# A change to a kernel

A Trainium2 kernel in raw Bass. Each change is traced through the code before it is run; then its result is given, and at the end why.

## The inputs

From the reference program:

~~~python
D_MODEL = 1024
BATCH = 1
SEQ = 128
DEPTH = 4
DEC_BATCH = 1
DEC_SEQ = 128
PAST_LEN = 128
GRID_W = 64
N_MIXERS = 4
N_LAYERS_FOURIER = (DEPTH + 3) // 4
N_LAYERS_NA = (DEPTH + 2) // 4
N_LAYERS_GMLP = (DEPTH + 1) // 4
N_LAYERS_SSD = DEPTH // 4
N_MOD = 6
EPS = 1e-6
NEG_INF = -1e30
FNET_GROUPS = 8
FNET_GROUP_DIM = D_MODEL // FNET_GROUPS
NA_HEADS = 16
NA_HEAD_DIM = D_MODEL // NA_HEADS
NA_WIN_ROWS_MAX = 8
NA_WIN_COLS = 16
NA_COL_BLOCK = 16
NA_COL_BAND = NA_COL_BLOCK + NA_WIN_COLS
CTX_Q_BLOCK = 128
GMLP_CHUNK = 128
GMLP_DFF = 2 * D_MODEL
GMLP_GROUPS = 8
GMLP_GROUP_DIM = GMLP_DFF // GMLP_GROUPS
SSD_D_INNER = 2 * D_MODEL
SSD_HEAD_DIM = 64
SSD_HEADS = SSD_D_INNER // SSD_HEAD_DIM
SSD_GROUPS = 8
SSD_STATE = 128
SSD_CONV = 4
SSD_CHUNK = 128
SSD_CONV_DIM = SSD_D_INNER + 2 * SSD_GROUPS * SSD_STATE
SSD_PROJ = SSD_D_INNER + SSD_CONV_DIM + 2 * SSD_HEADS
MOE_GROUPS = 4
MOE_EXPERTS_PER_GROUP = 4
MOE_EXPERTS = MOE_GROUPS * MOE_EXPERTS_PER_GROUP
~~~

## The kernel

This version passes the check below. Parts that the changes do not touch are left out, as marked.

~~~python
import numpy as np
import concourse.bass as bass
from concourse import mybir
from contextlib import ExitStack
FP32 = mybir.dt.float32
ALU = mybir.AluOpType
ACT = mybir.ActivationFunctionType
AX = mybir.AxisListType
P = 128
D = 1024
DC = D // P
S = 2
# ... lines 13 to 15 left out
RING = 4
SLOT_COLS = 512
# ... lines 18 to 22 left out
FF = 512
# ... lines 24 to 26 left out
HPG = 4
# ... lines 28 to 31 left out
CAP = 64
SLOTS = 2 * CAP
LOGITS = 32
PAIRS = E // 2
# ... lines 36 to 38 left out
ROUND_COLS = NMOD * D // ROUNDS
QUARTERS = 4
def ada_names(l, rounds=range(ROUNDS)):
    return [f"A{l}.{r}.{q}" for r in rounds for q in range(QUARTERS)]
V_FIRST = (4, 5, 6, 7, 0, 1, 2, 3)
def late_ada(n):
    rest = ada_names(n, (1, 2))
    if n == 1:
        return [], {0: rest[0:2], 1: rest[2:4]}
    return rest[:3], {0: rest[3:4], 1: rest[4:6], 2: rest[6:8]}
EVICTED = {1: {1: (1, 1)}, 2: {0: (2, 1), 2: (2, 2)}, 3: {0: (3, 1), 2: (3, 2)}}
TURNED = {1: {2: (1, 1)}, 2: {1: (2, 1), 3: (2, 2)}, 3: {1: (3, 1), 3: (3, 2)}}
def mixed(n, mains, lead=()):
    head, after = late_ada(n)
    out = list(head) + list(lead)
    for j, m in enumerate(mains):
        out += [m] + after.get(j, [])
    return out
MIX = [
    ada_names(0, (0, 1)) + ["O0"] + ada_names(0, (2,)) + ["O1"],
    ada_names(1, (0,)) + mixed(1, [f"Q{j}" for j in range(6)]) + ada_names(1, (2,)) + ["O0", "O1"] + ada_names(2, (0,)),
    mixed(2, [f"I{j}" for j in V_FIRST]) + ["O2", "O1", "O3", "O0"] + ada_names(3, (0,)),
    mixed(3, [f"X{j}" for j in range(8)], ["DT"]) + [f"Z{j}" for j in range(4)] + [f"O{j}" for j in range(4)],
]
MOE = []
for _x in range(PAIRS):
    MOE += [f"G{_x}.0", f"G{_x}.1", f"U{_x}.0", f"U{_x}.1"]
    if _x:
        MOE += [f"D{_x - 1}.0", f"D{_x - 1}.1"]
MOE += [f"D{PAIRS - 1}.0", f"D{PAIRS - 1}.1"]
# ... lines 69 to 75 stand in the diff
        first = ["U1.0", "G0.0", "G0.1", "U0.0", "U0.1", "U1.1", "G1.1", "G1.0"]
        return ada_names(0, (0,)) + ["O0", "O1"] + ada_names(0, (1, 2)) + first + MOE[8:]
    if n == 1:
        return MIX[1][:-4] + ["A2.0.0", "A2.0.1"] + first[:2] + ["A2.0.2", "A2.0.3"] + first[2:] + MOE[8:]
    if n == 2:
        return MIX[2][:-8] + ["O0", "O2", "O3", "O1"] + MIX[2][-4:-3] + first[:2] + MIX[2][-3:] + first[2:] + MOE[8:]
    return MIX[n] + first + MOE[8:]
ISSUE = [AT[_n, _w] for _n in range(DEPTH) for _w in issued(_n)]
assert sorted(ISSUE) == list(range(len(LOADS)))
GATED, TURNS, ROOMS = RING + 2, RING + 3, RING + 4
def places():
    room, before, use = [None] * len(LOADS), [None] * len(LOADS), [0] * len(LOADS)
    last, uses = {}, [0] * ROOMS
    for n in range(DEPTH):
        turn = None
        for w in issued(n):
            k = AT[n, w]
            if "." in w and w[0] in "GUD":
                if w == "G0.0":
                    turn = sorted(range(RING), key=lambda b: last[b]) + [TURNS, GATED, RING, RING + 1]
                b = turn[(k - AT[n, "G0.0"]) % ROOMS] if turn else RING + int(w[-1])
            elif n == 0 and w[0] == "O":
                b = RING + int(w[1])
            else:
                b = min(range(RING), key=lambda r: last.get(r, -1))
            room[k], before[k], use[k] = b, last.get(b), uses[b]
            last[b] = k
            uses[b] += 1
    return room, before, use
ROOM, BEFORE, USE = places()
FIRST_IN = {(b, n): min((i for i, k in enumerate(ISSUE) if ROOM[k] == b and LOADS[k][0] == n), default=None)
            for b in range(RING, ROOMS) for n in range(DEPTH)}
VECS = [("g1", DEPTH * DC), ("g2", DEPTH * DC), ("ada_b", DEPTH * NMOD * DC), ("cond", DC * S),
        ("gv", GDFF // P), ("gn", 2 * D // P), ("conv_w", 4 * XBC // P), ("conv_b", XBC // P)]
# ... lines 110 to 116 left out
def build(nc, a, o):
    ctx = ExitStack()
    with ctx:
        def sb(name, shape):
            return ctx.enter_context(nc.sbuf_tensor(name, shape, FP32))
        def sem(name):
            return ctx.enter_context(nc.semaphore(name))
        ring = sb("ring", [P, RING, DC * SLOT_COLS])
        hid = sb("hid", [P, S, D])
        xn = sb("xn", [P, S, D])
        at = sb("at", [P, DC, T])
        gate = sb("gate", [P, 2, S, D])
        acc = sb("acc", [P, S, D])
# ... lines 130 to 133 left out
        adarow = sb("adarow", [P, SLOT_COLS])
        gaterow = sb("gaterow", [P, SLOT_COLS])
# ... lines 136 to 143 left out
        outtmp = sb("outtmp", [P, 2, SLOT_COLS])
# ... lines 145 to 152 left out
        of_late = ctx.enter_context(nc.sbuf_tensor("of_late", [P, 2, CAP], mybir.dt.int32))
# ... lines 154 to 162 left out
        def carve(at0, *shape):
# ... lines 164 to 168 left out
            elif len(shape) == 3:
# ... lines 170 to 175 left out
        ysb = carve(2304, 1, D)
        ygated = [ysb, carve(4352, 1, D)]
        sgl = carve(3328, 1, FF)
        actv = carve(3840, 1, FF)
        actT = carve(4352, 2, FF // P, P)
        squares = [carve(10240, 1, D), carve(4352, 1, D)]
        vactT = adarow[:, :].rearrange("p (c n) -> p c n", c=FF // P)
        finalg = carve(0, 1, D)
        routers = carve(3072, 1, DEPTH * (DC + 1) * NR)
        rooms = [ring[:, i, :] for i in range(RING)] + [arena[:, 7424:11520], arena[:, 11520:15616]]
# ... lines 186 to 189 left out
        vtok = carve(4096, S, D)
        kcT = carve(6144, DC, P)
        vctx = carve(7168, 1, D)
# ... lines 193 to 215 left out
        zs = carve(8192, S, 2 * D)
# ... lines 217 to 233 left out
        gate_rows = nc.dram_tensor("gate_rows", (DEPTH, 2, S, D), FP32, kind="Internal").ap()
        psum = ctx.enter_context(nc.psum_tensor("psum", [P, 8, 512], FP32))
        ps = [psum[:, i, :] for i in range(8)]
        def bank(i, *shape):
# ... lines 238 to 240 left out
            elif len(shape) == 3:
# ... lines 242 to 248 left out
        def slot(k):
            return rooms[ROOM[k]].rearrange("p (c n) -> p c n", c=DC)
        spill_w = [gate[:, 0, :, :].rearrange("p s n -> p (s n)"), acc[:, :, :].rearrange("p s n -> p (s n)")]
        def slot_rows(k):
            return rooms[ROOM[k]].rearrange("p (c n) -> p c n", c=2)
        def slot_half(k, c, h):
            if ROOM[k] == GATED:
                half = spill_w[h]
            elif ROOM[k] == TURNS:
                half = (arena[:, 5376:7424], at[:, :, :].rearrange("p c t -> p (c t)"))[h]
            else:
                half = rooms[ROOM[k]][:, h * 2048:(h + 1) * 2048]
            return half.rearrange("p (c n) -> p c n", c=c)
        full = [sem(f"ring_full{i}") for i in range(ROOMS)]
        slot_done = sem("slot_done")
        vecs_in, mats_in, consts_in = sem("vecs_in"), sem("mats_in"), sem("consts_in")
        small_in = {i: sem(f"small_in{i}") for i in (1, 2, 3)}
        cond_ready = sem("cond_ready")
        x_in = sem("x_in")
        condp_zero = sem("condp_zero")
        bias_mm, bias_ev = sem("bias_mm"), sem("bias_ev")
        ada_mm, ada_ev = sem("ada_mm"), sem("ada_ev")
        turn_mm, mod_ready = sem("turn_mm"), sem("mod_ready")
        finalg_in = sem("finalg_in")
        gsc_ready = sem("gsc_ready")
        gate_saved, gate_in = sem("gate_saved"), sem("gate_in")
        sq_done, var_ready, rstd_ready, xn_ready = sem("sq_done"), sem("var_ready"), sem("rstd_ready"), sem("xn_ready")
        tr_mm, at_act, at_dve = sem("tr_mm"), sem("at_act"), sem("at_dve")
        o_mm, h_ready = sem("o_mm"), sem("h_ready")
        fold_ready, routers_ready = sem("fold_ready"), sem("routers_ready")
        parts_mm, parts_ev, route_mm = sem("parts_mm"), sem("parts_ev"), sem("route_mm")
        rexp = sem("router_exp_ready")
        rexp_in = sem("router_exp_in")
        tok_mm, tok_ev = sem("tok_mm"), sem("tok_ev")
        sel_ready, pos_mm, ov_known = sem("sel_ready"), sem("pos_mm"), sem("ov_known")
        count_mm, posr_ready, first_w = sem("count_mm"), sem("posr_ready"), sem("first_weights_ready")
        onehot_ready, gt_mm, gt_ev = sem("onehot_ready"), sem("gt_mm"), sem("gt_ev")
# ... lines 286 to 291 stand in the diff
        v_xt, v_at = sem("v_xt"), sem("v_at")
        dve_chain, pool_chain = sem("dve_chain"), sem("pool_chain")
        f1_mm, f1_ev, f2_mm, ft_ready = sem("f1_mm"), sem("f1_ev"), sem("f2_mm"), sem("ft_ready")
        qk_mm, qk_ev, v_mm, v_ev = sem("qk_mm"), sem("qk_ev"), sem("v_mm"), sem("v_ev")
        kt_mm, kt_ev = sem("ktok_mm"), sem("ktok_ev")
        s_mm, nm_ready, e_ready, p_ready = sem("scores_mm"), sem("nmax_ready"), sem("exp_ready"), sem("prob_ready")
        t_mm, pt_ready, av_mm, ot_ready = sem("probT_mm"), sem("probT_ready"), sem("av_mm"), sem("oT_ready")
        m_mm, m_ev = sem("gmlp_mm"), sem("gmlp_ev")
        vsq, vvar, vrstd, vn_ready = sem("v_sq"), sem("v_var"), sem("v_rstd"), sem("vn_ready")
        sp_mm, sp_ev = sem("spatial_mm"), sem("gated_ready")
        wsum_ready, rsum_ready = sem("block_sum_ready"), sem("rows_sum_ready")
        cross_mm, cross_ev = sem("cross_mm"), sem("cross_kept")
        x_mm, x_b, x_cv, x_act = sem("xbc_mm"), sem("xbc_tap"), sem("xbc_conv"), sem("xbc_ready")
        dt_exp, dt_ln = sem("dt_exp"), sem("dt_ln")
        dt_abs, a_exp = sem("dt_abs"), sem("a_exp")
        adt_ready, cum_mm, edec_ready = sem("adt_ready"), sem("cum_mm"), sem("edec_ready")
        z_mm, z_ev = sem("z_mm"), sem("z_ev")
        xt_mm, xt_ev = sem("xtok_mm"), sem("xtok_ev")
        own_ready, cb_masked, mixw_ready = sem("own_ready"), sem("cb_masked"), sem("mixw_ready")
        acs_ready, acs_saved, acs_in = sem("acs_ready"), sem("acs_saved"), [sem("acs_in_even"), sem("acs_in_odd")]
        seg_ready, dec_ready, m_ready = sem("seg_ready"), sem("decay_ready"), sem("mix_ready")
        cbw_ready = sem("cbw_ready")
        dtx_ready, yg_mm, y_done = sem("dtx_ready"), sem("yg_mm"), sem("y_done")
        off_ev = sem("off_ev")
        st_out = [sem("states_out_even"), sem("states_out_odd")]
        h0_in = [sem("h0_in_even"), sem("h0_in_odd")]
        ysq, yvar, yrstd, yt_mm, yt_ev = sem("y_sq"), sem("y_var"), sem("y_rstd"), sem("yT_mm"), sem("yT_ready")
# ... lines 319 to 321 left out
        def row_bank(x, i):
            return {LAST - 1: (4, 5, 0, 1), LAST: (2, 3, 4, 5)}.get(x, (6, 7, 1, 2))[i]
        def block_of(w, rows0, cols):
            return w[rows0:rows0 + D, cols].rearrange("(c p) n -> p c n", p=P)
        ctx.enter_context(nc.allow_non_contiguous_dma("small constants, weight blocks by rows"))
        block = ctx.enter_context(nc.Block())
        @block.sync
        def _(sp):
            def room_free(k):
                n = LOADS[k][0]
                if BEFORE[k] is not None:
                    sp.wait_ge(slot_done, BEFORE[k] + 1)
                if ROOM[k] >= RING and ISSUE[FIRST_IN[ROOM[k], n]] == k:
                    if ROOM[k] == GATED:
                        sp.wait_ge(h_ready, 8 * n + 4)
                    elif ROOM[k] == TURNS:
                        sp.wait_ge(tok_mm, 4 * (n + 1))
                    elif n == 1:
                        sp.wait_ge(ot_ready, S * DC)
                    elif n == 2:
                        sp.wait_ge(sp_ev, SG)
                        if ROOM[k] == RING + 1:
                            sp.wait_ge(cross_mm, 1)
                    elif n == 3:
                        sp.wait_ge(yt_mm, S * SG)
                        sp.wait_ge(ysq, S)
            def load(k, dst, src):
                room_free(k)
                sp.dma_start(dst, src).then_inc(full[ROOM[k]], 16)
            def dense_of(n, w):
                kind, j = w[0], int(w[1:]) if w != "DT" else 0
                if kind == "O":
                    if n == 0:
                        return block_of(a["fnet_w_o"][0], 0, slice(j * SLOT_COLS, (j + 1) * SLOT_COLS))
                    if n == 1:
                        return block_of(a["na_w_o"][0], 0, slice(j * SLOT_COLS, (j + 1) * SLOT_COLS))
                    w_out = a["gmlp_w_out"] if n == 2 else a["ssd_w_out"]
                    return block_of(w_out[0], j % 2 * D, slice(j // 2 * SLOT_COLS, (j // 2 + 1) * SLOT_COLS))
                src, j = {"Q": (a["na_w_qkv"], j), "I": (a["gmlp_w_in"], j), "X": (a["ssd_w_in"], 4 + j), "Z": (a["ssd_w_in"], j)}[kind]
                return block_of(src[0], 0, slice(j * SLOT_COLS, (j + 1) * SLOT_COLS))
            sp.dma_start(vecs[:, :], a["vecs"]).then_inc(vecs_in, 16)
            for k in ISSUE:
                n, w = LOADS[k]
                l = LAYERS[n]
                if k == 1:
                    sp.dma_start(mats[:, :, :], a["mats"]).then_inc(mats_in, 16)
                if k == AT[0, "A0.2.0"]:
                    sp.dma_start(routers[:, 0, 0:128], a["wgr"].rearrange("p l c e -> p (l c e)")).then_inc(consts_in, 16)
                    sp.dma_start(routers[:, 0, 128:640], a["wer"].rearrange("p l c e -> p (l c e)")).then_inc(consts_in, 16)
                    sp.dma_start(routers[:, 0, 640:656], a["moe_b_gr"].rearrange("l e -> (l e)").partition_broadcast(P)).then_inc(consts_in, 16)
                    sp.dma_start(routers[:, 0, 656:720], a["moe_b_er"].rearrange("l e -> (l e)").partition_broadcast(P)).then_inc(consts_in, 16)
                if k == 2:
                    sp.dma_start(hid[:, 0, :], a["x_prompt"][0]).then_inc(x_in, 16)
                    sp.dma_start(hid[:, 1, :], a["x_sample"][0]).then_inc(x_in, 16)
                if "." not in w:
                    if w == "DT":
                        load(k, slot(k)[:, :, 0:64], block_of(a["ssd_w_in"][0], 0, slice(2 * D + XBC, 2 * D + XBC + 64)))
                    else:
                        load(k, slot(k), dense_of(n, w))
                elif w[0] == "A":
                    la, r, q = (int(x) for x in w[1:].split("."))
                    rows = a["ada_w"][la].rearrange("(c p) n -> p c n", p=P)
                    load(k, slot_rows(k), rows[:, 2 * q:2 * q + 2, r * ROUND_COLS:(r + 1) * ROUND_COLS])
                else:
# ... lines 386 to 392 stand in the diff
                        room_free(k)
                        for h in range(2):
                            sp.dma_start(slot_half(k, c, h), rows[:, x + PAIRS * e, c * h:c * h + c, :]).then_inc(full[ROOM[k]], 16)
                    else:
                        load(k, rooms[ROOM[k]].rearrange("p (c n) -> p c n", c=2 * c), rows[:, x + PAIRS * e, :, :])
                if w == f"D{LAST}.1":
                    sp.wait_ge(ov_known, n + 1)
                    flag = sp.value_load(ovi[0:1, 0:1], min_val=0, max_val=1)
                    with sp.If(flag > 0):
                        sp.wait_ge(v_go, 1 * n + 1)
                        with sp.Fori(0, E) as e:
                            for q, wn in enumerate(("moe_w_gate", "moe_w_up", "moe_w_down")):
                                if q == 0:
                                    sp.wait_ge(v_y, e * 2 + (33 * n + 1))
                                else:
                                    sp.wait_ge(v_gu, e * 2 + (33 * n + 1 + q))
                                rows = a[wn][l].rearrange("e (p c) n -> e p c n" if q < 2 else "e (c p) n -> e p c n", p=P)[bass.ds(e, 1)]
                                for h in range(2):
                                    c = 4 if q < 2 else 2
                                    dst = spill_w[h].rearrange("p (c n) -> p c n", c=c)
                                    src = rows[:, :, c * h:c * h + c, :].rearrange("o p c n -> p (o c) n")
                                    sp.dma_start(dst, src).then_inc(v_w, 16)
                    with sp.Else():
                        sp.sem_inc(v_w, 96 * E)
            for s in range(S):
                for h in range(2):
                    cols = slice(h * 512, (h + 1) * 512)
                    sp.wait_ge(fin_ready, 2 * s + h + 1)
                    sp.dma_start(o["y_prompt" if s == 0 else "y_sample"][0][:, cols], xn[:, s, cols]).then_inc(fin_out, 16)
            sp.wait_ge(fin_out, 32 * S)
        @block.gpsimd
        def _(pool):
# ... lines 425 to 438 left out
            for n, l in enumerate(LAYERS):
# ... lines 440 to 463 left out
                if l == 3:
# ... lines 465 to 472 left out
                    def spread_rows(u):
                        s, g = divmod(u, SG)
# ... lines 475 to 483 left out
                    for u in range(S * SG):
                        s, g = divmod(u, SG)
# ... lines 486 to 519 left out
            pool.wait_ge(slot_done, AT[DEPTH - 1, f"U{LAST}.1"] + 1)
# ... lines 521 to 527 left out
        def _(pe):
            def arrive(k):
                pe.wait_ge(full[ROOM[k]], (32 if ROOM[k] in (GATED, TURNS) else 16) * (USE[k] + 1))
# ... lines 531 to 535 left out
            def dense_tok(k, s, dst, src=at, c0=0, nk=DC, start=True, stop=True, cols=SLOT_COLS, wc0=0):
# ... lines 537 to 540 left out
            def y_turned(u):
                s, g = divmod(u, SG)
# ... lines 543 to 549 left out
            def map_part(n, s, j, kk, src, halves):
                k = AT[n, f"O{j * halves + kk}"]
                arrive(k)
# ... lines 553 to 555 left out
                if s:
                    last.then_inc(slot_done, 1)
                elif kk == halves - 1:
                    last.then_inc(o_mm, 1)
            def cross_map(n):
                def product(rows, cols, b, c0=0, c1=DC):
                    for c in range(c0, c1):
                        last = nc.tensor.matmul(ps[b][:, :], rows[:, c, :], cols(c), start=(c == 0), stop=(c == DC - 1))
# ... lines 564 to 567 left out
                product(half_of(0, 0), block(2), 4).then_inc(slot_done, 1)
                pe.wait_ge(sp_ev, SG - 1)
                pe.wait_ge(rsum_ready, 1)
                product(rows_10, lambda c: top_sum[:, c * SLOT_COLS:(c + 1) * SLOT_COLS], 2).then_inc(cross_mm, 1)
                arrive(AT[n, "O3"])
# ... lines 573 to 575 left out
                product(half_of(1, 1), block(1), 6).then_inc(slot_done, 1)
                pe.wait_ge(rsum_ready, 3)
                pe.wait_ge(wsum_ready, 5)
                product(rows_d, block(3), 7).then_inc(slot_done, 1)
                pe.wait_ge(rsum_ready, 4)
                product(rows_12, lambda c: low_sum[c // 4][:, c % 4 * SLOT_COLS:(c % 4 + 1) * SLOT_COLS], 1).then_inc(cross_mm, 1)
                arrive(AT[n, "O0"])
# ... lines 583 to 585 left out
                product(rows_1, block(0), 3, 6, DC).then_inc(slot_done, 1)
            def first_map():
# ... lines 588 to 601 left out
                last.then_inc(slot_done, 1)
            def scan_map(n, s, j, q):
                k = AT[n, f"O{2 * j + q // 2}"]
                arrive(k)
# ... lines 606 to 608 left out
                if s and q % 2:
                    last.then_inc(slot_done, 1)
            def ada_slot(n, w):
                l, r, q = (int(x) for x in w[1:].split("."))
                k = AT[n, w]
                arrive(k)
                if q == 0 and 3 * l + r:
                    pe.wait_ge(ada_ev, 3 * l + r)
                for c in range(2):
                    for g in range(4):
                        last = nc.tensor.matmul(ps[7][32 * g:32 * g + 32, :], condp[:, 2 * q + c, :],
                                                slot_rows(k)[:, c, g * SLOT_COLS:(g + 1) * SLOT_COLS],
                                                start=(q == 0 and c == 0), stop=False)
                last.then_inc(slot_done, 1)
                if q == QUARTERS - 1:
                    for m in range(4):
                        for g in range(4):
                            hh, i = divmod(l * NMOD * DC + r * 16 + g * 4 + m, 96)
# ... lines 627 to 653 left out
            def norm_transposes(n, which):
                for s in range(S):
# ... lines 656 to 661 left out
                    elif n and which == 0:
# ... lines 663 to 692 left out
            for n, l in enumerate(LAYERS):
# ... lines 694 to 697 left out
                elif n == 1:
# ... lines 699 to 705 left out
                if l == 0:
                    def fourier_rows(u):
                        s, gp = divmod(u, 4)
# ... lines 709 to 732 left out
                elif l == 1:
                    for j in range(6):
                        k = AT[n, f"Q{j}"]
                        arrive(k)
                        if j < 4:
                            for mh in range(2):
# ... lines 739 to 743 left out
                                last.then_inc(slot_done if mh else qk_mm, 1)
                        else:
                            for s in range(S):
# ... lines 747 to 749 left out
                                last.then_inc(slot_done if s else v_mm, 1)
# ... lines 751 to 760 left out
                    def scores(u):
                        s, j = divmod(u, DC)
# ... lines 763 to 772 left out
                    def prob_transposes(u):
                        s, j = divmod(u, DC)
# ... lines 775 to 781 left out
                    def weighted_values(u):
                        s, j = divmod(u, DC)
# ... lines 784 to 817 left out
                elif l == 2:
                    for i, j in enumerate(V_FIRST):
                        k = AT[n, f"I{j}"]
                        arrive(k)
                        for x in range(2):
# ... lines 823 to 830 left out
                            last.then_inc(slot_done if x else m_mm, 1)
# ... lines 832 to 846 left out
                else:
                    k = AT[n, "DT"]
                    arrive(k)
                    for s in range(S):
                        last = dense_tok(k, s, ps[4][:, s * 64:(s + 1) * 64], cols=64)
                    last.then_inc(slot_done, 1)
                    for j in range(8):
                        k = AT[n, f"X{j}"]
                        arrive(k)
                        for x in range(2):
# ... lines 857 to 861 left out
                            last.then_inc(slot_done if x else x_mm, 1)
# ... lines 863 to 877 left out
                    def z_half(j, s, half, dst):
                        last = dense_tok(k_z + j, s, dst, c0=half * DC // 2, wc0=half * DC // 2, nk=DC // 2,
                                         start=(half == 0), stop=(half == 1))
                        if half:
                            last.then_inc(slot_done if s else z_mm, 1)
                    arrive(k_z)
# ... lines 884 to 891 left out
                    def group_inputs(u):
                        s, g = divmod(u, SG)
# ... lines 894 to 901 left out
                    def group_outputs(u):
                        s, g = divmod(u, SG)
# ... lines 904 to 924 left out
                    for i in range(S * SG + 1):
                        if i + 1 < S * SG:
                            group_inputs(i + 1)
                        if 1 <= i <= 12:
                            e = (i - 1) // 2
                            s, j = divmod(e, 3)
                            if i % 2:
                                arrive(k_z + j + 1)
# ... lines 933 to 979 left out
                def turned_weights(x):
                    G = PAIRS * n + x
                    pe.wait_ge(gt_ev, G)
# ... lines 983 to 985 left out
                def gather_first():
                    G = PAIRS * n
                    pe.wait_ge(onehot_ready, G + 1)
                    pe.wait_ge(xg_ev, 2 * G)
# ... lines 990 to 1016 left out
                def pair_rows(x, w, b):
                    k = AT[n, f"{w}{x}.0"]
                    by_rows = (w, x) in BY_ROWS
                    arrive(k)
                    if not by_rows:
                        arrive(k + 1)
                    for h in range(2):
                        if h and by_rows:
                            arrive(k + 1)
# ... lines 1026 to 1029 left out
                        for c in range(4):
                            for e in range(2):
                                rows = xg[:, 4 * h + c, e * CAP:(e + 1) * CAP]
                                block_rows = slot_half(k + h, 4, e) if by_rows else slot_half(k + e, 4, h)
                                last = nc.tensor.matmul(ps[b][e * CAP:(e + 1) * CAP, :], rows, block_rows[:, c, :],
                                                        start=(h == 0 and c == 0), stop=(h == 1 and c == 3))
                        if by_rows:
                            last.then_inc(slot_done, 1)
                    if not by_rows:
                        last.then_inc(slot_done, 2)
                def gate_product(x):
                    pe.wait_ge(sg_ready, PAIRS * n + x)
                    pair_rows(x, "G", 0)
                def up_product(x):
                    pe.wait_ge(act_ready, PAIRS * n + x)
                    if x >= 2:
                        pe.wait_ge(out_scaled, 4 * (PAIRS * n + x - 2) + 3)
                    pair_rows(x, "U", 1)
                def act_transposes(x):
                    pe.wait_ge(act_ready, PAIRS * n + x + 1)
                    pe.wait_ge(actT_ev, PAIRS * n + x)
                    if x >= 2:
                        pe.wait_ge(out_scaled, 4 * (PAIRS * n + x - 2) + 4)
                    for c in range(FF // P):
                        last = nc.tensor.transpose(bank(2, 4, P)[:, c, :], actv[:, 0, c * P:(c + 1) * P], mat("ident"))
                    last.then_inc(actT_mm, 1)
                def down_product(x, between=None):
                    pe.wait_ge(actT_ev, PAIRS * n + x + 1)
                    pe.wait_ge(y_ev, LAST * n + x)
# ... lines 1059 to 1083 stand in the diff
                        pe.wait_ge(y_ev, LAST * n + x + 1)
                    pe.wait_ge(gt_ev, G + 1)
                    pe.wait_ge(actT_ev, min(G + 2, PAIRS * (n + 1)))
                    if x >= LAST - 1:
                        pe.wait_ge(xg_ev, 2 * PAIRS * (n + 1))
                        pe.wait_ge(xg_merged, MERGES * (n + 1))
                    if x:
                        pe.wait_ge(out_scaled, 4 * G)
# ... lines 1092 to 1098 stand in the diff
                def spilled():
                    pe.wait_ge(actT_ev, PAIRS * n + LAST + 1)
                    pe.wait_ge(y_ev, LAST * n + LAST)
                    pe.wait_ge(out_scaled, 4 * (PAIRS * n + LAST))
                    for s in range(S):
                        for h in range(2):
                            for c in range(4):
                                last = nc.tensor.transpose(bank(4 + 2 * s + h, 4, P)[:, c, :], xn[:, s, (4 * h + c) * P:(4 * h + c + 1) * P],
                                                           mat("ident"))
                            last.then_inc(v_xt, 1)
                    pe.wait_ge(v_at, 4 * (n + 1))
                    pe.sem_inc(v_y, 1)
                    pe.sem_inc(v_gu, 1)
                    pe.sem_inc(v_t, 1)
                    with pe.Fori(0, E) as e:
                        for q in range(2):
                            pe.wait_ge(v_w, e * 96 + (1536 * n + 32 * (q + 1)))
                            for s in range(S):
                                for c in range(DC):
                                    last = nc.tensor.matmul(ps[4 * q + s][:, :], at[:, c, s * P:(s + 1) * P],
                                                            spill_w[c // 4].rearrange("p (c n) -> p c n", c=4)[:, c % 4, :],
                                                            start=(c == 0), stop=(c == DC - 1))
                            last.then_inc(v_gu, 1)
                        for s in range(S):
                            pe.wait_ge(v_act, e * 2 + (33 * n + s + 2))
                            for c in range(FF // P):
                                last = nc.tensor.transpose(bank(2, 4, P)[:, c, :], actv[:, 0, c * P:(c + 1) * P], mat("ident"))
# ... lines 1126 to 1129 left out
                            for j in range(2):
                                for c in range(FF // P):
                                    last = nc.tensor.matmul(ps[6 + j][:, :], vactT[:, c, :],
                                                            spill_w[c // 2].rearrange("p (c n) -> p c n", c=2)[:, c % 2, j * SLOT_COLS:(j + 1) * SLOT_COLS],
                                                            start=(c == 0), stop=(c == FF // P - 1))
# ... lines 1135 to 1138 left out
                for x in range(PAIRS):
                    gate_product(x)
                    up_product(x)
                    if x:
# ... lines 1143 to 1145 left out
                        if x < LAST:
# ... lines 1147 to 1153 left out
                    if x < LAST:
                        gather(x + 1, 1)
                    if x == LAST:
# ... lines 1157 to 1165 left out
                down_product(LAST)
                scatter(LAST)
        @block.scalar
        def _(act):
# ... lines 1170 to 1175 left out
            def ada_evicted(l, r):
# ... lines 1177 to 1181 left out
                elif r == 1:
# ... lines 1183 to 1195 left out
            def stream_stats(n, which, s):
# ... lines 1197 to 1206 left out
                A(stat[:, 4 + s:5 + s], stat[:, 2 + s:3 + s], ACT.Sqrt, scale=float(D)).then_inc(rstd_ready, 1)
# ... lines 1208 to 1226 left out
            for n, l in enumerate(LAYERS):
# ... lines 1228 to 1238 left out
                elif l == 1:
                    for u in range(8):
                        j, mh = divmod(u, 2)
                        if mh:
                            act.wait_ge(slot_done, AT[n, f"Q{j}"] + 1)
# ... lines 1244 to 1271 left out
                elif l == 2:
                    for u in range(16):
                        i, x = divmod(u, 2)
                        j = V_FIRST[i]
                        if x:
                            act.wait_ge(slot_done, AT[n, f"I{j}"] + 1)
# ... lines 1278 to 1294 left out
                    act.wait_ge(slot_done, AT[n, "O2"] + 1)
# ... lines 1296 to 1298 left out
                else:
# ... lines 1300 to 1306 left out
                    for u in range(17):
                        if u < 16:
                            j, x = divmod(u, 2)
                            if x:
                                act.wait_ge(slot_done, AT[n, f"X{j}"] + 1)
# ... lines 1312 to 1328 left out
                    def gate_z(j, s, src):
                        if s:
                            act.wait_ge(slot_done, AT[n, f"Z{j}"] + 1)
# ... lines 1332 to 1346 left out
                    def y_scaled(u):
                        s, g = divmod(u, SG)
# ... lines 1349 to 1410 left out
                def y_evicted(x):
                    act.wait_ge(slot_done, AT[n, f"D{x}.1"] + 1)
# ... lines 1413 to 1428 left out
                for x in range(PAIRS):
                    act.wait_ge(slot_done, AT[n, f"G{x}.1"] + 1)
# ... lines 1431 to 1435 left out
                    A(actT[:, x % 2, :, :], bank(2, 4, P), ACT.Copy).then_inc(actT_ev, 1)
                    if x:
                        y_evicted(x - 1)
                        if x < LAST:
                            gathered(x + 1, 0)
                    if x < LAST:
                        gathered(x + 1, 1)
                    if x == LAST:
# ... lines 1444 to 1453 left out
        def _(dve):
# ... lines 1455 to 1467 left out
            def norm_root(t, s):
                dve.wait_ge(sq_done, 2 * (S * t + s) + 2)
                link(V.tensor_scalar(stat[:, 2 + s:3 + s], stat[:, 20 + 2 * s:21 + 2 * s], stat[:, 21 + 2 * s:22 + 2 * s], D * EPS, ALU.add, ALU.add))
# ... lines 1471 to 1506 left out
            def add_mixer(n, k_last):
                t = 2 * n + 1
                for i in range(2 * S):
                    s, j = divmod(i, 2)
                    if s:
                        dve.wait_ge(slot_done, k_last[j] + 1)
# ... lines 1513 to 1534 left out
            def arrive(k):
                dve.wait_ge(full[ROOM[k]], 16 * (USE[k] + 1))
            def block_sum(dst, n, i, j, op, cols=slice(0, 4096)):
                return V.tensor_tensor(dst, rooms[ROOM[AT[n, f"O{i}"]]][:, cols], rooms[ROOM[AT[n, f"O{j}"]]][:, cols], op)
            def top_sums(n):
                arrive(AT[n, "O0"])
                arrive(AT[n, "O2"])
                block_sum(top_sum, n, 0, 2, ALU.add).then_inc(wsum_ready, 1)
                arrive(AT[n, "O3"])
                dve.wait_ge(wsum_ready, 1)
                block_sum(rooms[ROOM[AT[n, "O2"]]], n, 2, 3, ALU.subtract).then_inc(wsum_ready, 1)
            def cross_added(n):
# ... lines 1547 to 1554 left out
                arrive(AT[n, "O1"])
                dve.wait_ge(slot_done, AT[n, "I3"] + 1)
# ... lines 1557 to 1559 left out
                block_sum(rooms[ROOM[AT[n, "O1"]]], n, 1, 0, ALU.subtract).then_inc(wsum_ready, 1)
# ... lines 1561 to 1564 left out
                block_sum(rooms[ROOM[AT[n, "O3"]]], n, 3, 0, ALU.add).then_inc(wsum_ready, 1)
# ... lines 1566 to 1570 left out
                dve.wait_ge(slot_done, AT[n, "O1"] + 1)
                link(V.tensor_tensor(part_11, ps[6][:, :], kept_5, ALU.subtract))
                link(onto(1, 0, ps[6][:, :], 1))
                dve.wait_ge(slot_done, AT[n, "O3"] + 1)
# ... lines 1575 to 1584 left out
                dve.wait_ge(slot_done, AT[n, "O0"] + 1)
# ... lines 1586 to 1636 left out
            def spill_known(n):
                link(V.scalar_tensor_tensor(wspill[:, :, :], place[:, :, :], float(CAP), w16[:, :, :], ALU.is_gt, ALU.mult))
                link(V.tensor_scalar(spilt[:, 0:E], posr[:, S + 1, :], float(CAP), None, ALU.is_gt))
                link(V.tensor_reduce(spilt[:, E:E + 1], spilt[:, 0:E], AX.X, ALU.max))
                V.tensor_copy(ovi[:, :], spilt[:, E:E + 1]).then_inc(ov_known, 1)
            of_first_pair = lambda v: v.rearrange("p s (e x) -> p s e x", e=2)[:, :, :, 0:1].to_broadcast([P, S, 2, CAP])
            def onehot_first(n):
# ... lines 1644 to 1649 left out
                slots = mats[:, MAT_AT["iota"], 1:CAP + 1].unsqueeze(1).unsqueeze(1).to_broadcast([P, S, 2, CAP])
# ... lines 1651 to 1656 left out
            def permutations(n):
# ... lines 1658 to 1660 left out
                link(V.tensor_scalar(taken[:, 1:S + 1, :], posr[:, S:S + 2, :], float(CAP), None, ALU.min))
                link(V.tensor_scalar(before, posr[:, 0:S, :], float(CAP), None, ALU.min))
                link(V.tensor_tensor(before, before, taken[:, 0:S, :], ALU.subtract))
                link(V.tensor_tensor(count, taken[:, 1:S + 1, :], taken[:, 0:S, :], ALU.subtract))
                link(V.scalar_tensor_tensor(kept, posr[:, 0:S, :], float(CAP), sel16[:, :, :], ALU.is_lt, ALU.mult))
# ... lines 1666 to 1672 left out
                link(V.scalar_tensor_tensor(v, v, float(CAP), of_half(count, 1), ALU.is_ge, ALU.mult))
# ... lines 1674 to 1677 left out
                link(V.scalar_tensor_tensor(at_b, of_half(posr[:, 0:S, :], 1), float(CAP), of_half(kept, 1), ALU.add, ALU.mult))
# ... lines 1679 to 1692 left out
            def merged(n, x, t):
                if t == 0:
                    starts = taken[:, 1, :].rearrange("p (e x) -> p e x", e=2)[:, :, x:x + 1].to_broadcast([P, 2, CAP])
                    link(V.tensor_tensor(of_late[:, :, :], mats[:, MAT_AT["iota"], 0:CAP].unsqueeze(1).to_broadcast([P, 2, CAP]), starts, ALU.is_ge))
# ... lines 1697 to 1701 left out
            for n, l in enumerate(LAYERS):
# ... lines 1703 to 1716 left out
                if l == 0:
                    for u in range(8):
                        s, gp = divmod(u, 4)
# ... lines 1720 to 1729 left out
                elif l == 1:
# ... lines 1731 to 1733 left out
                    for j in range(2):
                        for s in range(S):
                            if s:
                                dve.wait_ge(slot_done, AT[n, f"Q{4 + j}"] + 1)
# ... lines 1738 to 1744 left out
                    for i in range(U + 4):
                        if i < U:
                            s, j = divmod(i, DC)
# ... lines 1748 to 1759 left out
                        if i >= 4:
                            v = i - 4
                            s, j = divmod(v, DC)
# ... lines 1763 to 1768 left out
                elif l == 2:
# ... lines 1770 to 1794 left out
                else:
                    dve.wait_ge(slot_done, AT[n, "DT"] + 1)
# ... lines 1797 to 1799 left out
                    both = lambda r: dtb[:, r, :].unsqueeze(1).to_broadcast([P, S, 64])
                    link(V.tensor_tensor(W2(0), bank(4, S, 64), both(0), ALU.add))
# ... lines 1802 to 1815 left out
                    V.scalar_tensor_tensor(adt[:, :, :], W2(7), -1.0, both(1), ALU.mult, ALU.mult).then_inc(adt_ready, 1)
# ... lines 1817 to 1838 left out
                    def of_group(u):
                        s, g = divmod(u, SG)
                        return s, g, 2 * (u % 2), [slice(d * SH + g * HPG, d * SH + (g + 1) * HPG) for d in range(2)]
                    def group_operands(u):
# ... lines 1843 to 1846 left out
                        rows = (ttri2 if u % 2 else ttri).rearrange("p d (h l) -> p d h l", h=HPG)
                        for h in range(HPG):
                            hh = g * HPG + h
                            last = V.scalar_tensor_tensor(segs[:, u % 2, h * P:(h + 1) * P], rows[:, 0, h, :], adt[:, s, hh:hh + 1], rows[:, 1, h, :],
# ... lines 1851 to 1879 left out
                    def y_root_input(s):
                        dve.wait_ge(ysq, s + 1)
                        root_input(12 + s, 14 + s, 2 * D, yvar)
# ... lines 1883 to 1898 left out
                def activated(x):
                    dve.wait_ge(sg_ready, PAIRS * n + x + 1)
                    dve.wait_ge(slot_done, AT[n, f"U{x}.1"] + 1)
                    if PAIRS * n + x:
                        dve.wait_ge(actT_mm, PAIRS * n + x)
                    turned = lambda v: v.rearrange("p (q c) -> p q c", c=FF // P)
                    V.tensor_tensor(actv[:, 0, :].rearrange("p (c q) -> p q c", c=FF // P), turned(sgl[:, 0, :]), turned(ps[1]), ALU.mult)\
                        .then_inc(act_ready, 1)
                def add_rows(x, i):
                    G = PAIRS * n + x
                    s, j = divmod(i, 2)
                    cols = slice(j * 512, (j + 1) * 512)
                    dve.wait_ge(out_mm, 4 * G + i + 1)
                    V.tensor_tensor(outtmp[:, j, :], ps[row_bank(x, i)][:, :], gate[:, 1, s, cols], ALU.mult).then_inc(out_scaled, 1)
                    dve.wait_ge(out_scaled, 4 * G + i + 1)
                    if x:
                        dve.wait_ge(out_added, 4 * (LAST * n + x - 1) + i + 1)
                    V.tensor_tensor(hid[:, s, cols], hid[:, s, cols], outtmp[:, j, :], ALU.add).then_inc(out_added, 1)
                def spilled():
                    V.memset(stat[:, 28:29], 0.0).then_inc(v_go, 1)
                    dve.wait_ge(out_added, 4 * LAST * (n + 1))
# ... lines 1920 to 1935 left out
                                .then_inc(v_added, 1)
                    dve.wait_ge(v_added, 33 * n + 2 * E + 1)
                dve.wait_ge(gate_in, 16 * (2 * n + 2))
                build_onehot(n, 1)
                for x in range(PAIRS):
                    activated(x)
                    if x == 0 and n in (1, 2):
                        modulation(n + 1, 0)
                    if x < LAST:
                        merged(n, x + 1, 0)
                    if x:
                        for i in range(3):
                            add_rows(x - 1, i)
                    if x < LAST:
                        merged(n, x + 1, 1)
                    if x:
                        add_rows(x - 1, 3)
                    if x + 2 < PAIRS:
                        build_onehot(n, x + 2)
                    if x == LAST:
                        dve.wait_ge(ov_known, n + 1)
                        flag = dve.value_load(ovi[0:1, 0:1], min_val=0, max_val=1)
                        with dve.If(flag > 0):
                            spilled()
                        with dve.Else():
                            dve.sem_inc(v_go, 1)
                            dve.sem_inc(v_act, 2 * E + 1)
# ... lines 1963 to 1972 stand in the diff
                    s, j = divmod(i, 2)
                    cols = slice(j * 512, (j + 1) * 512)
                    dve.wait_ge(out_mm, 4 * G + i + 1)
                    dve.wait_ge(out_added, 4 * (LAST * n + LAST - 1) + i + 1)
                    V.tensor_tensor(hid[:, s, cols], hid[:, s, cols], ps[row_bank(LAST, i)][:, :], ALU.add).then_inc(h_ready, 1)
                t = 2 * (n + 1)
                add_last(0)
                add_last(1)
                norm_root(t, 0)
                add_last(2)
                dve.wait_ge(h_ready, 8 * n + 6)
                norm_scale(t, 0)
                add_last(3)
                norm_root(t, 1)
                dve.wait_ge(h_ready, 8 * (n + 1))
                norm_scale(t, 1)
_AS_GIVEN = ["x_prompt", "x_sample", "cache_v", "ada_w", "final_g", "fnet_w_o", "na_w_qkv", "na_w_o",
             "gmlp_w_in", "gmlp_b_s", "gmlp_w_out", "ssd_w_in", "ssd_a_log", "ssd_dt_bias", "ssd_d_skip", "ssd_w_out",
             "moe_b_gr", "moe_b_er", "moe_w_gate", "moe_w_up", "moe_w_down"]
_OUTS = [("y_prompt", (1, P, D)), ("y_sample", (1, P, D)),
         ("new_cache_k", (1, 1, HEADS, P, HD)), ("new_cache_v", (1, 1, HEADS, P, HD)),
         ("new_state_ssm_fwd", (1, 1, SH, HD, P)), ("new_state_ssm_bwd", (1, 1, SH, HD, P))]
def constant_matrices():
    i = np.arange(P)
    r, c = i[:, None], i[None, :]
    angle = 2 * np.pi * ((r * c) % P) / P
    grid_w, win = 64, 16
# ... lines 2000 to 2007 left out
def lay_out(x):
# ... lines 2009 to 2024 left out
    arrays["h0T"] = np.ascontiguousarray(
        np.stack([x["state_ssm_fwd"][0, 0].reshape(2 * D, P).T, x["state_ssm_bwd"][0, 0].reshape(2 * D, P).T], 1))
# ... lines 2027 to 2038 left out
~~~

## The check

Each version is built for the chip and then run in the instruction-level simulator with its race detector on. The run must end, and the outputs must be finite and agree with the reference within bounds. A version can fail by a data race, a semaphore race, a deadlock, NaN or inf, wrong values, a read of memory that it has not written, or a refusal by the build. The simulator fills memory that was never written with NaN and refuses most reads of bytes that still belong to an earlier tile.

## Change 1, to the kernel above

~~~diff
--- before.py
+++ after.py
@@ -69,7 +69,7 @@
 LOADS = [(n, w) for n in range(DEPTH) for w in MIX[n] + MOE]
 AT = {nw: k for k, nw in enumerate(LOADS)}
 LAST = PAIRS - 1
-BY_ROWS = (("G", 0), ("D", LAST))
+BY_ROWS = (("G", 0),)
 def issued(n):
     first = ["U1.0", "U1.1", "G0.0", "G0.1", "U0.0", "U0.1", "G1.1", "G1.0"]
     if n == 0:
@@ -286,6 +286,7 @@
         xg_mm, xg_ev, xg_merged = sem("xg_mm"), sem("xg_ev"), sem("xg_merged")
         sg_ready, act_ready, actT_mm, actT_ev = sem("sg_ready"), sem("act_ready"), sem("actT_mm"), sem("actT_ev")
         y_ev, out_mm = sem("y_ev"), sem("out_mm")
+        last_in = sem("last_down_in")
         out_scaled, out_added = sem("out_scaled"), sem("out_added")
         v_go, v_w, v_gu, v_sg, v_act = sem("v_go"), sem("v_w"), sem("v_gu"), sem("v_sg"), sem("v_act")
         v_t, v_t_ev, v_y, v_scaled, v_added = sem("v_t"), sem("v_t_ev"), sem("v_y"), sem("v_scaled"), sem("v_added")
@@ -386,7 +387,12 @@
                     x, e = (int(v) for v in w[1:].split("."))
                     c = 2 if w[0] == "D" else 4
                     rows = a[{"G": "moe_w_gate", "U": "moe_w_up", "D": "moe_w_down"}[w[0]]][l].rearrange("e (p c) n -> p e c n", p=P)
-                    if (w[0], x) in BY_ROWS:
+                    if (w[0], x) == ("D", LAST):
+                        both = rooms[ROOM[k]].rearrange("p (e c n) -> p e c n", e=2, c=4)
+                        whole = a["moe_w_down"][l].rearrange("e (p c) n -> p e c n", p=P)[:, :, :, e * SLOT_COLS:(e + 1) * SLOT_COLS]
+                        load(k, both[:, 0, :, :], whole[:, x, :, :])
+                        sp.dma_start(both[:, 1, :, :], whole[:, x + PAIRS, :, :]).then_inc(last_in, 16)
+                    elif (w[0], x) in BY_ROWS:
                         half = rows.rearrange("p (e x) c n -> p x e c n", e=2)[:, x, :, c * e:c * e + c, :]
                         load(k, rooms[ROOM[k]].rearrange("p (e c n) -> p e c n", e=2, c=c), half)
                     elif ROOM[k] in (GATED, TURNS):
@@ -1059,25 +1065,30 @@
                     if 2 <= x < LAST:
                         pe.wait_ge(out_scaled, 4 * (PAIRS * n + x - 2) + 2)
                     k = AT[n, f"D{x}.0"]
+                    if x == LAST:
+                        for j in range(2):
+                            arrive(k + j)
+                            pe.wait_ge(last_in, 16 * (2 * n + j + 1))
+                            for c in range(FF // P):
+                                for e in range(2):
+                                    block_cols = rooms[ROOM[k + j]].rearrange("p (e c n) -> p e c n", e=2, c=4)[:, e, c, :]
+                                    last = nc.tensor.matmul(ps[6 + j][e * CAP:(e + 1) * CAP, :], actT[:, x % 2, c, e * CAP:(e + 1) * CAP], block_cols,
+                                                            start=(c == 0), stop=(c == FF // P - 1))
+                            last.then_inc(slot_done, 1)
+                        return
                     arrive(k)
-                    if x < LAST:
-                        arrive(k + 1)
+                    arrive(k + 1)
                     for h in range(2):
-                        if h and x == LAST:
-                            arrive(k + 1)
                         if h and between is not None:
                             act_transposes(between)
                         for c in range(2):
                             for j in range(2):
                                 for e in range(2):
-                                    rows = slot_half(k + h, 2, e) if x == LAST else slot_half(k + e, 2, h)
+                                    rows = slot_half(k + e, 2, h)
                                     last = nc.tensor.matmul(ps[6 + j][e * CAP:(e + 1) * CAP, :], actT[:, x % 2, 2 * h + c, e * CAP:(e + 1) * CAP],
                                                             rows[:, c, j * SLOT_COLS:(j + 1) * SLOT_COLS],
                                                             start=(h == 0 and c == 0), stop=(h == 1 and c == 1))
-                        if x == LAST:
-                            last.then_inc(slot_done, 1)
-                    if x < LAST:
-                        last.then_inc(slot_done, 2)
+                    last.then_inc(slot_done, 2)
                 def scatter(x):
                     G = PAIRS * n + x
                     if x < LAST:
@@ -1092,7 +1103,7 @@
                     for i in range(4):
                         s, j = divmod(i, 2)
                         if x == LAST:
-                            pe.wait_ge(out_scaled, 4 * G + i + 1)
+                            pe.wait_ge(out_scaled, 4 * G + 2 * j + s + 1)
                         rows = ygated[s if x == LAST else 0]
                         nc.tensor.matmul(ps[row_bank(x, i)][:, :], ghT[:, x % 3, s * P:(s + 1) * P], rows[:, 0, j * SLOT_COLS:(j + 1) * SLOT_COLS],
                                          start=True, stop=True).then_inc(out_mm, 1)
@@ -1963,10 +1974,10 @@
                             dve.sem_inc(v_added, 2 * E + 1)
                             dve.sem_inc(v_scaled, 4 * E)
                 G = PAIRS * n + LAST
-                dve.wait_ge(slot_done, AT[n, f"D{LAST}.1"] + 1)
                 dve.wait_ge(out_mm, 4 * G)
                 for i in range(4):
-                    s, j = divmod(i, 2)
+                    j, s = divmod(i, 2)
+                    dve.wait_ge(slot_done, AT[n, f"D{LAST}.{j}"] + 1)
                     V.tensor_tensor(ygated[s][:, 0, j * 512:(j + 1) * 512], ps[6 + j][:, :], gate[:, 1, s, j * 512:(j + 1) * 512],
                                     ALU.mult).then_inc(out_scaled, 1)
                 def add_last(i):
~~~

### Trace

1. The hunks, in diff order:
   - `BY_ROWS` loses `("D", LAST)`.
   - A new semaphore `last_in` is made.
   - The SP queue loads `D{LAST}.0` and `D{LAST}.1` as column halves. Expert x goes to `both[:, 0]` and counts on `full[ROOM[k]]`; expert x + PAIRS goes to `both[:, 1]` and counts on `last_in`.
   - `down_product(LAST)` loops over the column half j, into bank 6 and then bank 7, with one `slot_done` increment per j.
   - `scatter(LAST)` waits for `out_scaled` at `4 * G + 2 * j + s + 1`.
   - The DVE scaling loop goes j-major and waits on `slot_done` per j.

2. Rooms. `E` is not printed in the kernel, but `MOE_EXPERTS` is 16, so PAIRS = 8 and LAST = 7. `MOE` has 48 entries: for x >= 1, G and U take four and D of x - 1 takes two, with D7.0 and D7.1 at indices 46 and 47. `turn[(k - AT[n, "G0.0"]) % ROOMS]` with ROOMS = 8 gives turn[6] = RING and turn[7] = RING + 1. These are the plain arena rooms of 4096 columns, so the GATED and TURNS halves are not involved. The preceding users are indices 38 and 39, which are D5.0 and D5.1.

3. Shapes and layout. Does the new view fit and match actT? The view `"p (e c n) -> p e c n", e=2, c=4` holds 2 * 4 * 512 = 4096 columns, the whole room. The source `"e (p c) n -> p e c n"` gives c = 512 / 128 = 4 and is sliced to 512 output columns; indexing x leaves [128, 4, 512] on both sides. `activated` stores row 4q + c of FF at column c*128 + q, so chunk c of actT has row 4q + c on partition q. This is the same order as `(p c)`. The contraction is correct over the four values of c.

4. PSUM. For j = 0 the matmuls go to `ps[6][0:64]` and `ps[6][64:128]`, with `start=(c == 0)` for each e. Could one start wipe the other's bits? The Trainium skill (PSUM page) says a starting matmul clears the bits over the bank and only the 32-partition quadrants it writes. Expert 0 has quadrants 0 and 1, expert 1 has 2 and 3, so interleaving them is safe. The DVE reads bank 6 while PE fills bank 7; those are different banks.

5. Does the earlier scaling overwrite an operand still in use? `ygated[1]` is `carve(4352, 1, D)`, columns 4352 to 5376, and `actT` is `carve(4352, 2, 4, 128)`, the same 1024 columns. With x = 7, `actT[:, 1]` lies at 4864 to 5376.
   - At i = 0 (j = 0, s = 0) the write goes to `ysb`; its older readers, scatter(6), are covered by `dve.wait_ge(out_mm, 4 * G)`.
   - At i = 1 (j = 0, s = 1) it goes to 4352 to 4864, which is `actT[:, 0]`, last used by D6. PE issued those matmuls before D7's, and the wait for D7.0 in `slot_done` comes after them.
   - At i = 3 (j = 1, s = 1) it goes to 4864 to 5376, the live actT, but only after `slot_done` reaches D7.1 + 1, when the last matmul reading it has ended.
   The j-major order is what keeps this overlap safe.

6. Counts. The DVE's i-th increment is now for (j, s) with number 2j + s. `scatter` at i = 1 has s = 0, j = 1 and waits for 4G + 3, which is the DVE's third write, (j = 1, s = 0). At i = 2, s = 1, j = 0 it waits for 4G + 2, which is (0, 1). All four match, and the total per pair remains 4. `slot_done` still rises by two, in LOADS order. `add_last` follows `out_mm`, whose order has not changed.

7. Now `last_in`. The SP queue writes, for k = D7.0,
   `sp.dma_start(both[:, 1, :, :], whole[:, x + PAIRS, :, :]).then_inc(last_in, 16)`
   and then the same for D7.1. PE waits
   `pe.wait_ge(last_in, 16 * (2 * n + j + 1))`.
   For n = 0 that is 16 before j = 0 and 32 before j = 1. Can the wait for 16 be met by increments of D7.1's transfer? That needs both transfers in flight together.

8. Is D7.1's issue held behind PE's use of D7.0? D7.1 passes `room_free`, which waits `slot_done` for D5.1 + 1. D5 ends with `last.then_inc(slot_done, 2)`, which frees both rooms at one moment. The first-in-room waits apply only to the first load of the layer in each room, and D7.1 is not that. No line between the two loads waits on `last_in` or on D7.0's `slot_done`. SP therefore issues four DMAs in a row: half 0 and half 1 of D7.0, then half 0 and half 1 of D7.1.

9. Does the queue order their completions? The Trainium skill (DMA page) says completion is not FIFO per issuing engine. It says a DMA runs on up to 16 engines that finish independently, each adding its own increment, and that when two DMAs in flight share a semaphore a lower threshold can pass before the earlier one has fully landed, the second's early increments filling the count. Here 12 increments of D7.0's second half and 4 of D7.1's meet 16, and PE then reads `both[:, 1]` of D7.0 with engines' data missing.

10. Does the `arrive(k + j)` just before close this? It waits on `full[ROOM[k]]`, which only the first half raises. That covers expert x and says nothing about the transfer into `both[:, 1]`. At j = 1 the threshold 32 needs both transfers complete, so that wait is sound; the j = 0 wait is not. In later layers the base is exact, since layer n's D7 loads follow PE's earlier waits; the same pair collides again at 32n + 16.

11. Compare the existing two-DMA counters with printed waits. In the GATED and TURNS rooms both halves raise one `full`, but PE waits for 32, the total of both. `v_w` is waited for at multiples of 32, with the next pair held back by `v_gu`. `acs_in`, `st_out` and `h0_in` are split into even and odd semaphores. Only `last_in` takes an intermediate threshold with two transfers outstanding.

12. Forecast: layout, banks, the actT overlap and the counts of `out_scaled` all close. The fault is structural: the wait at 16 * (2n + 1) can be met by increments from either of two unordered DMAs, on every layer, whatever values happen to be read. The data race on `both[:, 1]` follows from that wait, so the semaphore race is the first expected report.

Verdict before the run: it fails with a semaphore race (chance of passing: 6 in 100).

### Result

The version failed with a semaphore race.

~~~text
SemaphoreRace: PE (I-2490) waits for semaphore $164 last_down_in >= 16, which can be met by SP (I-188) (incremented it to 16) and also by SP (I-191) (incremented it to 32): on hardware the wait may pass after either.
~~~

## Trying a fix

Step 9 found this, with steps 8 and 10. The message's PE wait `last_down_in >= 16` is j = 0 in layer 0; SP I-188 is likely D7.0's second half and I-191 D7.1's. Each half needs its own counter, waited at 16 per layer.

~~~diff
--- before.py
+++ after.py
@@ -287,5 +287,5 @@
         sg_ready, act_ready, actT_mm, actT_ev = sem("sg_ready"), sem("act_ready"), sem("actT_mm"), sem("actT_ev")
         y_ev, out_mm = sem("y_ev"), sem("out_mm")
-        last_in = sem("last_down_in")
+        last_in = [sem("last_down_in_0"), sem("last_down_in_1")]
         out_scaled, out_added = sem("out_scaled"), sem("out_added")
         v_go, v_w, v_gu, v_sg, v_act = sem("v_go"), sem("v_w"), sem("v_gu"), sem("v_sg"), sem("v_act")
@@ -392,5 +392,5 @@
                         whole = a["moe_w_down"][l].rearrange("e (p c) n -> p e c n", p=P)[:, :, :, e * SLOT_COLS:(e + 1) * SLOT_COLS]
                         load(k, both[:, 0, :, :], whole[:, x, :, :])
-                        sp.dma_start(both[:, 1, :, :], whole[:, x + PAIRS, :, :]).then_inc(last_in, 16)
+                        sp.dma_start(both[:, 1, :, :], whole[:, x + PAIRS, :, :]).then_inc(last_in[e], 16)
                     elif (w[0], x) in BY_ROWS:
                         half = rows.rearrange("p (e x) c n -> p x e c n", e=2)[:, x, :, c * e:c * e + c, :]
@@ -1069,5 +1069,5 @@
                         for j in range(2):
                             arrive(k + j)
-                            pe.wait_ge(last_in, 16 * (2 * n + j + 1))
+                            pe.wait_ge(last_in[j], 16 * (n + 1))
                             for c in range(FF // P):
                                 for e in range(2):
~~~

Each counter gains 16 per layer from one transfer. The next layer's D7.j load waits for that layer's D5.1 in `slot_done`, which PE raises only after passing this layer's wait, so no later increment can stand in. The patch adds one semaphore and changes no layout or `slot_done` count. The remaining risk is a second fault in the reordered scaling or its overlap with `actT`, hidden until now; the printed orderings speak against it. Chance of passing: 90 in 100.

The patched version passed the check.

The run confirms that one counter per column half removes the reported race and that no second fault shows in the simulator; the patched version was not run on a chip. The patch cures the fault, gives up no overlap, and adds one semaphore. "waits for that layer's D5.1" is true only of D7.1: D7.0 waits for D5.0, though one `then_inc(slot_done, 2)` raises both counts.

## Why change 1 failed

The Trainium skill's DMA page gives the rule: a DMA's engines finish independently, so a second DMA in flight on the same semaphore can fill a threshold before the first has landed. Before the change each D7 load was one DMA, counted on its own room's `full[ROOM[k]]` and awaited by `arrive`. By that page a chip could be harmed as well: PE could read old weights still lying in the room.

The trace in hindsight. The forecast was right, and by the message's own cause. Steps 8 and 9 decided it: the D5 waits do not separate the two second-half loads, and "12 increments of D7.0's second half and 4 of D7.1's" do make 16.

Step 5's "The j-major order is what keeps this overlap safe" is false: the wait on `AT[n, f"D{LAST}.{j}"]` does that, since columns 4864 to 5376 are written only at j = 1, after `slot_done` has passed D7.1, in either order of the loop. Step 11 also leaves out `v_y`, which holds back the `v_w` pair at `q == 0`; `v_gu` holds back the other two. Step 11's "Only `last_in` takes an intermediate threshold" rests on left-out lines: the waits on `consts_in`, `x_in` and `small_in`, and the transfers that raise `gate_in`, are not printed.

The patched version's pass settles, for the checker, the layout, bank, `actT` overlap and `out_scaled` questions of steps 3 to 6, since the patch leaves them alone. Step 12's data race on `both[:, 1]` was never reported; the patched wait removes it too.

To carry over. When several DMAs count on one semaphore, check for each wait below their total whether a later transfer can be issued before the wait has passed and also before the transfers that the wait counts have landed; the queue's issue order does not make the first one land first.
